# Feed-forward up-projection: per-layer variants of the TensorE instruction stream around the weight projections

A Trainium2 kernel in Tile, reviewed for correctness before it was run.

## The reference

~~~python
import math
import jax, jax.numpy as jnp
from jax import lax
import numpy as np
D_MODEL = 1024
BATCH = 1
SEQ = 256
DEPTH = 4
N_MIXERS = 3
N_HEADS = 16
HEAD_DIM = 64
ATTN_SCALE = HEAD_DIM ** -0.5
BLOCK = 128
NUM_BUCKETS = 32
MAX_DISTANCE = 2048
RMS_EPS = 1e-6
NEG_INF = -1e30
FORCE_SCORE = 1e9
DIL_CONFIGS = ((128, 1), (512, 4), (2048, 16))
N_DIL = len(DIL_CONFIGS)
A_IN = N_DIL * 3 * N_HEADS * HEAD_DIM
B_KV_HEADS = 2
B_WINDOW = 128
B_IN = (N_HEADS + 2 * B_KV_HEADS) * HEAD_DIM
C_KV_HEADS = 2
CMP_BLOCK = 32
CMP_STRIDE = 16
SEL_BLOCK = 64
N_SELECT = 16
C_WINDOW = 512
CMP_HIDDEN = 256
C_IN = N_HEADS * HEAD_DIM + 6 * C_KV_HEADS * HEAD_DIM + 3 * N_HEADS
D_FF = 2816
CONV_WIDTH = 3
N_A = (DEPTH + 2) // 3
N_B = (DEPTH + 1) // 3
N_C = DEPTH // 3
kernel_name = 'hybrid_dilated_sink_nsa_trunk'
def rms_norm(x, g):
    xf = x.astype(jnp.float32)
    y = xf * lax.rsqrt(jnp.mean(xf * xf, axis=-1, keepdims=True) + RMS_EPS)
    return (y * g.astype(jnp.float32)).astype(x.dtype)
def t5_bucket(dist):
    max_exact = NUM_BUCKETS // 2
    d = jnp.maximum(dist, 0)
    df = jnp.maximum(d, 1).astype(jnp.float32)
    large = max_exact + (jnp.log(df / max_exact) / math.log(MAX_DISTANCE / max_exact)
                         * (NUM_BUCKETS - max_exact)).astype(jnp.int32)
    large = jnp.minimum(large, NUM_BUCKETS - 1)
    return jnp.where(d < max_exact, d, large)
def banded_attention(q, k, v, max_dist, stride, table, sinks=None, with_lse=False):
    N, L, H, D = q.shape
    G = k.shape[2]
    R = H // G
    nb = -(-L // BLOCK)
    Lp = nb * BLOCK
    pad = Lp - L
    n_prev = -(-max_dist // BLOCK)
    KB = (n_prev + 1) * BLOCK
    qb = jnp.pad(q, ((0, 0), (0, pad), (0, 0), (0, 0))).reshape(N, nb, BLOCK, G, R, D)
    def band(t):
        tp = jnp.pad(t, ((0, 0), (n_prev * BLOCK, pad), (0, 0), (0, 0)))
        return jnp.concatenate([tp[:, j * BLOCK:j * BLOCK + Lp].reshape(N, nb, BLOCK, G, D)
                                for j in range(n_prev + 1)], axis=2)
    kb, vb = band(k), band(v)
    dist = jnp.arange(BLOCK)[:, None] + n_prev * BLOCK - jnp.arange(KB)[None, :]
    key_pos = (jnp.arange(nb)[:, None, None] - n_prev) * BLOCK + jnp.arange(KB)[None, None, :]
    valid = (dist >= 0) & (dist <= max_dist) & (key_pos >= 0)
    bias = table[t5_bucket(dist * stride)].astype(jnp.float32).transpose(2, 0, 1).reshape(G, R, BLOCK, KB)
    logits = jnp.einsum('nbqgrd,nbkgd->nbgrqk', qb, kb).astype(jnp.float32) * ATTN_SCALE + bias
    logits = jnp.where(valid[None, :, None, None], logits, NEG_INF)
    m = jnp.max(logits, axis=-1, keepdims=True)
    if sinks is not None:
        s = sinks.astype(jnp.float32).reshape(1, 1, G, R, 1, 1)
        m = jnp.maximum(m, s)
    p = jnp.exp(logits - m)
    den = jnp.sum(p, axis=-1, keepdims=True)
    norm = den if sinks is None else den + jnp.exp(s - m)
    out = jnp.einsum('nbgrqk,nbkgd->nbqgrd', (p / norm).astype(v.dtype), vb).reshape(N, Lp, H, D)[:, :L]
    if not with_lse:
        return out
    lse = (m + jnp.log(den))[..., 0].transpose(0, 1, 4, 2, 3).reshape(N, Lp, H)[:, :L]
    return out, lse
def dilated_attention(h, w_in, w_o, table):
    B, S, _ = h.shape
    qkv = (h @ w_in).reshape(B, S, N_DIL, 3, N_HEADS, HEAD_DIM)
    outs, lses = [], []
    for g, (window, dil) in enumerate(DIL_CONFIGS):
        L = S // dil
        def to_strided(t):
            return t.reshape(B, L, dil, N_HEADS, HEAD_DIM).transpose(0, 2, 1, 3, 4).reshape(B * dil, L, N_HEADS, HEAD_DIM)
        q, k, v = (to_strided(qkv[:, :, g, i]) for i in range(3))
        o, lse = banded_attention(q, k, v, window // dil, dil, table, with_lse=True)
        outs.append(o.reshape(B, dil, L, N_HEADS, HEAD_DIM).transpose(0, 2, 1, 3, 4).reshape(B, S, N_HEADS, HEAD_DIM))
        lses.append(lse.reshape(B, dil, L, N_HEADS).transpose(0, 2, 1, 3).reshape(B, S, N_HEADS))
    wts = jax.nn.softmax(jnp.stack(lses, axis=0), axis=0)
    o = outs[0] * wts[0, ..., None].astype(outs[0].dtype)
    for g in range(1, N_DIL):
        o = o + outs[g] * wts[g, ..., None].astype(outs[g].dtype)
    return o.reshape(B, S, N_HEADS * HEAD_DIM) @ w_o
def sink_window_attention(h, w_in, sinks, w_o, table):
    B, S, _ = h.shape
    HQ, HK = N_HEADS * HEAD_DIM, B_KV_HEADS * HEAD_DIM
    qkv = h @ w_in
    q = qkv[..., :HQ].reshape(B, S, N_HEADS, HEAD_DIM)
    k = qkv[..., HQ:HQ + HK].reshape(B, S, B_KV_HEADS, HEAD_DIM)
    v = qkv[..., HQ + HK:].reshape(B, S, B_KV_HEADS, HEAD_DIM)
    o = banded_attention(q, k, v, B_WINDOW - 1, 1, table, sinks=sinks)
    return o.reshape(B, S, HQ) @ w_o
def nsa_attention(h, w_in, cmp_pos, cmp_w1, cmp_w2, w_o, table):
    B, S, _ = h.shape
    G, R = C_KV_HEADS, N_HEADS // C_KV_HEADS
    HQ, HK = N_HEADS * HEAD_DIM, C_KV_HEADS * HEAD_DIM
    proj = h @ w_in
    q = proj[..., :HQ].reshape(B, S, G, R, HEAD_DIM)
    kv = proj[..., HQ:HQ + 6 * HK].reshape(B, S, 6, G, HEAD_DIM)
    gates = jax.nn.sigmoid(proj[..., HQ + 6 * HK:].reshape(B, S, 3, N_HEADS, 1))
    k_c, v_c, k_s, v_s, k_w, v_w = (kv[:, :, i] for i in range(6))
    pos = jnp.arange(S)
    nc = (S - CMP_BLOCK) // CMP_STRIDE + 1
    starts = jnp.arange(nc) * CMP_STRIDE
    idx = starts[:, None] + jnp.arange(CMP_BLOCK)[None, :]
    def compress(t, i):
        blocks = t[:, idx] + cmp_pos[i][None, None, :, None, :]
        flat = blocks.transpose(0, 1, 3, 2, 4).reshape(B, nc, G, CMP_BLOCK * HEAD_DIM)
        return jax.nn.gelu(flat @ cmp_w1[i], approximate=True) @ cmp_w2[i]
    kc, vc = compress(k_c, 0), compress(v_c, 1)
    logits_c = jnp.einsum('bsgrd,bcgd->bgrsc', q, kc).astype(jnp.float32) * ATTN_SCALE
    valid_c = (starts + CMP_BLOCK - 1)[None, :] <= pos[:, None]
    p_c = jax.nn.softmax(jnp.where(valid_c, logits_c, NEG_INF), axis=-1) \
        * jnp.any(valid_c, axis=-1)[:, None].astype(jnp.float32)
    o_c = jnp.einsum('bgrsc,bcgd->bsgrd', p_c.astype(vc.dtype), vc).reshape(B, S, N_HEADS, HEAD_DIM)
    ns = S // SEL_BLOCK
    k_sel = min(N_SELECT, ns)
    blk = jnp.arange(ns)
    overlap = ((starts[:, None] < (blk[None, :] + 1) * SEL_BLOCK)
               & (starts[:, None] + CMP_BLOCK > blk[None, :] * SEL_BLOCK)).astype(jnp.float32)
    imp = jnp.einsum('bgrsc,cj->bsgj', p_c, overlap)
    cur = (pos // SEL_BLOCK)[:, None]
    forced = ((blk[None, :] == 0) | (blk[None, :] == cur) | (blk[None, :] == cur - 1))[:, None, :]
    allowed = (blk[None, :] <= cur)[:, None, :]
    score = jnp.where(forced, FORCE_SCORE, jnp.where(allowed, imp, NEG_INF))
    sel = lax.top_k(score, k_sel)[1]
    nqb = S // BLOCK
    q_blocks = q.reshape(B, nqb, BLOCK, G, R, HEAD_DIM).transpose(1, 0, 2, 3, 4, 5)
    sel_blocks = sel.reshape(B, nqb, BLOCK, G, k_sel).transpose(1, 0, 2, 3, 4)
    pos_blocks = pos.reshape(nqb, BLOCK)
    b_ix = jnp.arange(B)[:, None, None, None]
    g_ix = jnp.arange(G)[None, None, :, None]
    table_g = table.reshape(NUM_BUCKETS, G, R)
    def selected_block(args):
        qb, sb, pb = args
        kpos = (sb[..., None] * SEL_BLOCK + jnp.arange(SEL_BLOCK)).reshape(B, BLOCK, G, k_sel * SEL_BLOCK)
        kg = k_s[b_ix, kpos, g_ix]
        vg = v_s[b_ix, kpos, g_ix]
        dist = pb[None, :, None, None] - kpos
        bias = table_g[t5_bucket(dist), g_ix].astype(jnp.float32).transpose(0, 2, 4, 1, 3)
        lg = jnp.einsum('bqgrd,bqgkd->bgrqk', qb, kg).astype(jnp.float32) * ATTN_SCALE + bias
        lg = jnp.where((dist >= 0).transpose(0, 2, 1, 3)[:, :, None], lg, NEG_INF)
        p = jax.nn.softmax(lg, axis=-1)
        return jnp.einsum('bgrqk,bqgkd->bqgrd', p.astype(vg.dtype), vg)
    o_s = lax.map(selected_block, (q_blocks, sel_blocks, pos_blocks))
    o_s = o_s.transpose(1, 0, 2, 3, 4, 5).reshape(B, S, N_HEADS, HEAD_DIM)
    o_w = banded_attention(q.reshape(B, S, N_HEADS, HEAD_DIM), k_w, v_w, C_WINDOW - 1, 1, table)
    o = gates[:, :, 0] * o_c + gates[:, :, 1] * o_s + gates[:, :, 2] * o_w
    return o.reshape(B, S, HQ) @ w_o
def conv_ffn(h, w_up, conv_w, conv_b, w_down):
    S = h.shape[1]
    u = h @ w_up
    up = jnp.pad(u, ((0, 0), (CONV_WIDTH - 1, 0), (0, 0)))
    c = conv_b + up[:, CONV_WIDTH - 1:] * conv_w[CONV_WIDTH - 1]
    for j in range(CONV_WIDTH - 1):
        c = c + up[:, j:j + S] * conv_w[j]
    gate, val = jnp.split(c, 2, axis=-1)
    return (jax.nn.gelu(gate, approximate=True) * val) @ w_down
def setup_inputs(seed: int = 0) -> dict:
    key = jax.random.key(seed)
    ks = jax.random.split(key, 17)
    HQ = N_HEADS * HEAD_DIM
    def nrm(k, shape, scale):
        return jax.random.normal(k, shape, jnp.float32) * scale
    return {
        'x': nrm(ks[0], (BATCH, SEQ, D_MODEL), 1.0),
        'rel_table': nrm(ks[1], (NUM_BUCKETS, N_HEADS), 0.3),
        'norm_gains': 1.0 + nrm(ks[2], (DEPTH, 4, D_MODEL), 0.05),
        'a_w_in': nrm(ks[3], (N_A, D_MODEL, A_IN), D_MODEL ** -0.5),
        'a_w_o': nrm(ks[4], (N_A, HQ, D_MODEL), HQ ** -0.5),
        'b_w_in': nrm(ks[5], (N_B, D_MODEL, B_IN), D_MODEL ** -0.5),
        'b_sinks': nrm(ks[6], (N_B, N_HEADS), 0.5),
        'b_w_o': nrm(ks[7], (N_B, HQ, D_MODEL), HQ ** -0.5),
        'c_w_in': nrm(ks[8], (N_C, D_MODEL, C_IN), D_MODEL ** -0.5),
        'c_cmp_pos': nrm(ks[9], (N_C, 2, CMP_BLOCK, HEAD_DIM), 0.1),
        'c_cmp_w1': nrm(ks[10], (N_C, 2, CMP_BLOCK * HEAD_DIM, CMP_HIDDEN), (CMP_BLOCK * HEAD_DIM) ** -0.5),
        'c_cmp_w2': nrm(ks[11], (N_C, 2, CMP_HIDDEN, HEAD_DIM), CMP_HIDDEN ** -0.5),
        'c_w_o': nrm(ks[12], (N_C, HQ, D_MODEL), HQ ** -0.5),
        'ffn_w_up': nrm(ks[13], (DEPTH, D_MODEL, 2 * D_FF), D_MODEL ** -0.5),
        'ffn_conv_w': nrm(ks[14], (DEPTH, CONV_WIDTH, 2 * D_FF), 0.5),
        'ffn_conv_b': nrm(ks[15], (DEPTH, 2 * D_FF), 0.01),
        'ffn_w_down': nrm(ks[16], (DEPTH, D_FF, D_MODEL), D_FF ** -0.5),
    }
def reference(x, rel_table, norm_gains, a_w_in, a_w_o, b_w_in, b_sinks, b_w_o,
              c_w_in, c_cmp_pos, c_cmp_w1, c_cmp_w2, c_w_o,
              ffn_w_up, ffn_conv_w, ffn_conv_b, ffn_w_down):
    h = x
    for i in range(DEPTH):
        kind, j = i % N_MIXERS, i // N_MIXERS
        g = norm_gains[i]
        y = rms_norm(h, g[0])
        if kind == 0:
            y = dilated_attention(y, a_w_in[j], a_w_o[j], rel_table)
        elif kind == 1:
            y = sink_window_attention(y, b_w_in[j], b_sinks[j], b_w_o[j], rel_table)
        else:
            y = nsa_attention(y, c_w_in[j], c_cmp_pos[j], c_cmp_w1[j], c_cmp_w2[j], c_w_o[j], rel_table)
        h = h + rms_norm(y, g[1])
        y = conv_ffn(rms_norm(h, g[2]), ffn_w_up[i], ffn_conv_w[i], ffn_conv_b[i], ffn_w_down[i])
        h = h + rms_norm(y, g[3])
    return h
_drawn_inputs = setup_inputs
def setup_inputs(seed=0):
    import zlib
    import numpy as np
    out = dict(_drawn_inputs(seed))
    spreads = {}
    factors = {'ffn_conv_b': 3.01}
    for name, (base, spread) in spreads.items():
        noise = np.random.default_rng([zlib.crc32(name.encode()), seed]).standard_normal(out[name].shape)
        drawn = base * np.exp(spread * noise) if base else spread * noise
        out[name] = __import__('jax').numpy.asarray(drawn.astype(out[name].dtype))
    for name, factor in factors.items():
        out[name] = (out[name] * factor).astype(out[name].dtype)
    return out
~~~

## The kernel before

This version passed the check below.

Parts that the change does not touch are left out, as marked.

~~~python
import math
from contextlib import ExitStack
import numpy as np
import concourse.bass as bass
import concourse.tile as tile
from concourse import mybir
from concourse.masks import make_identity
F32 = mybir.dt.float32
F32R = mybir.dt.float32r
BF16 = mybir.dt.bfloat16
AF = mybir.ActivationFunctionType
ALU = mybir.AluOpType
AX = mybir.AxisListType
PSUM = bass.MemoryType.PSUM
DRAM = bass.MemoryType.DRAM
P = 128
D = 1024
KB = D // P
S = 256
H = 16
HD = 64
NPAIR = H // 2
DEPTH = 4
N_MIXERS = 3
D_FF = 2816
NFF = D_FF // P
NUM_BUCKETS = 32
MAX_DISTANCE = 2048
EPS = 1e-6
BIG = 1e30
DILATIONS = ((128, 1), (512, 4), (2048, 16))
ROW_B, ROW_C, NROW = 1024, 1408, 1792
SCALE = 0.125
UNIT = 1024
U = 1
EVERY = 1
HOLD = 8
AHEAD = 8
ACT_LAG = 3
RAW = 4
ROWS = [slice(0, 64), slice(64, P)]
TILES = [slice(0, P), slice(P, S)]
TURNS = [slice(0, S, 2), slice(1, S, 2)]
WBUFS = 6
TUNED = {'DUPM': 'pool', 'EVC2': '0', 'EVC3': '0', 'CS': 'gg', 'CM': '13', 'BM': '13', 'FREE': '0', 'EVB1': '0', 'EVB4': '0', 'EVC1': '0', 'EVC4': '0', 'EVF': '0', 'BS': 'gv', 'AS': 'vv', 'AEV': '3', 'TAIL': '2', 'CH1': '1', 'CR4': '0', 'CR6': '0', 'BR4': '0', 'BR6': '1', 'XF': '5', 'XA': '4', 'XB': '3', 'XC': '2', 'PFH': '1', 'WARM': '0', 'RG': 'V', 'ORD': '1', 'E1': '3', 'G1': '1', 'X1': '1', 'GATE': 'G', 'CH0': '0', 'CW0': '9', 'CW1': '9', 'PB': '6', 'PTB': '4', 'VHB': '0', 'VHC': '0', 'BPO': '4', 'CPO': '4', 'BLAG': '1', 'CLAG': '1', 'FDB': 'v', 'FDC': 'v', 'FD': 'v', 'FDL': 'v', 'QB': '5', 'VB': '3', 'PA': '6', 'BA': '2', 'AO': '0', 'AQ': '3', 'AV': '0'}
XF = int(TUNED.get("XF", "3"))
XA = int(TUNED.get("XA", "3"))
XB = int(TUNED.get("XB", "3"))
XC = int(TUNED.get("XC", "2"))
def EV(x):
    return int(TUNED.get("EV" + x, "0" if x == "F" else "1"))
BB = int(TUNED.get("BB", "4"))
FREE = int(TUNED.get("FREE", "1"))
TAIL = int(TUNED.get("TAIL", "2"))
ORD = int(TUNED.get("ORD", "1"))
GATE = TUNED.get("GATE", "D")
PB = int(TUNED.get("PB", "8"))
PTB = int(TUNED.get("PTB", "2"))
VB = int(TUNED.get("VB", "3"))
QBUFS = int(TUNED.get("QB", "6"))
def opt(name, default):
    return TUNED.get(name, default)
MIXER = [i % N_MIXERS for i in range(DEPTH)]
# ... lines 64 to 70 left out
def a_units(w_in, w_o):
    HQ = H * HD
    out = []
    def qk(hp):
        for g in range(3):
            for i in range(2):
                c0 = (g * 3 + i) * HQ + hp * P
                out.append(unit_cols(w_in, slice(c0, c0 + P)))
    def v(hp, groups):
        for g in groups:
# ... lines 81 to 95 left out
def b_units(w_in, w_o):
    HQ = H * HD
# ... lines 98 to 102 left out
def c_units(w_in, w1, w_o):
    HQ = H * HD
    kv = [slice(HQ + i * P, HQ + (i + 1) * P) for i in range(6)]
    out = tok_units(w_in[:, np.concatenate([pair_cols(r) for r in range(4)])])
    out += tok_units(np.concatenate([w_in[:, kv[3]], w_in[:, kv[5]]], 1))
    out += [unit_cols(w_in, kv[i]) for i in (0, 1, 2, 4)]
    gate = np.zeros((D, P), w_in.dtype)
    gate[:, : 3 * H] = w_in[:, HQ + 6 * P :]
    out.append(unit_cols(gate, slice(0, P)))
    for i in range(2):
        blocks = w1[i].reshape(16, P, 256)
# ... lines 114 to 118 left out
def ff_units(w_up, w_down):
    out = tok_units(np.concatenate([w_up[:, c : c + P] for c in (0, D_FF, P, D_FF + P)], 1))
    out += tok_units(np.concatenate([w_up[:, c : c + P] for c in (2 * P, D_FF + 2 * P)], 1))
    for i in range(3, NFF):
        out.append(unit_cols(w_up, slice(i * P, (i + 1) * P)))
        out.append(unit_cols(w_up, slice(D_FF + i * P, D_FF + (i + 1) * P)))
    out += [w_down[k * P : (k + 1) * P] for k in range(NFF)]
    return out
# ... lines 127 to 168 left out
    onehot[t5_bucket(np.maximum(dist, 0))[ok], cols[ok]] = 1.0 / SCALE
    onehot[NUM_BUCKETS, ~ok] = -BIG / SCALE
    pos = np.arange(S).reshape(2, P).T
    valid = (16 * np.arange(16) + 31)[None, None] <= pos[:, :, None]
    mask_c = np.where(valid, 0.0, BIG).astype(np.float32)
    mask_c = np.broadcast_to(mask_c[:, :, None], (P, 2, 8, 16)).reshape(P, 256)
    any_c = np.broadcast_to((pos >= 31).astype(np.float32)[:, :, None], (P, 2, 8)).reshape(P, 16)
    slot = (np.arange(P)[:, None] // 16 == np.arange(8)[None]).astype(np.float32)
    return onehot, np.concatenate([mask_c, any_c, slot], 1).copy()
def halves(first, end):
    cut = max(first, end - 2)
    return [(k, h) for k in range(first, cut) for h in range(2)] + [(k, h) for h in range(2) for k in range(cut, end)]
class Trunk:
    def __init__(self, ctx, tc, ins, out, layers):
        self.tc, self.nc, self.ctx, self.ins, self.out, self.layers = tc, tc.nc, ctx, ins, out, layers
        nc = self.nc
        def pool(name, bufs=1, space=None):
            kw = {} if space is None else {"space": space}
            return ctx.enter_context(tc.tile_pool(name=name, bufs=bufs, **kw))
        self.const = pool("const")
        self.work = pool("work")
        self.small = pool("small", 6)
        self.wpool = pool("weights")
        self.dram = pool("scratch", 1, DRAM)
        self.psum = pool("psum", 1, PSUM)
        self.unit = 0
        self.behind = []
        self.marks = []
# ... lines 197 to 201 left out
    def ps_mm(self, name):
        return self.psum.tile([P, 512], F32, tag="mm", bufs=2, name=name)
    def ps_one(self, name):
        return self.psum2.tile([P, 512], F32, tag="one", bufs=2, name=name)
    def ps_big(self, name):
        return self.psum2.tile([P, 2, 512], F32, tag="big", bufs=1, name=name)
    def ps_tr(self, name):
        return self.psum.tile([P, 512], F32, tag="tr", bufs=2, name=name)
    def ps_ot(self, name):
        return self.psum.tile([P, 512], F32, tag="ot", bufs=2, name=name)
    def ps_y(self, t, name):
        if t == 1 and self.two_banks:
            y = self.ps_big(f"y1_{name}")
            return [y[:, i] for i in range(2)]
        return [(self.ps_mm, self.ps_one)[t](f"y{t}_{i}_{name}") for i in range(2)]
    def split(self, hi, lo, src, engine=None, vh=False):
        if vh:
            self.nc.vector.tensor_copy(hi, src)
        else:
            self.nc.scalar.activation(hi, src, AF.Copy)
        (engine or self.nc.vector).tensor_tensor(lo, src, hi.bitcast(F32), op=ALU.subtract)
    def load(self, c):
        raw = self.wpool.tile([P, U * UNIT], F32, tag="raw", bufs=RAW, name=f"raw{c}")
        self.nc.sync.dma_start(raw, self.ins["weights"][c])
        return raw
    def next_unit(self, pool=None):
        nc = self.nc
        u = self.unit
        if u in self.at_unit:
            self.at_unit.pop(u)()
        self.unit += 1
        c, j = divmod(u, U)
        self.behind = [x for x in self.behind if u < x[0] + x[2]]
# ... lines 235 to 241 left out
        hi = pool.tile([P, UNIT], F32R, tag="wh", bufs=bufs, name=f"wh{u}")
        lo = pool.tile([P, UNIT], F32R, tag="wl", bufs=bufs, name=f"wl{u}")
        with ExitStack() as ctx:
            for ins in self.bounds[u]:
                ctx.enter_context(self.tc.issue_after(ins))
            gp = self.pool_every and u % self.pool_every == 0
            vh = self.vhi and u % self.vhi == 0
            raw = self.raw[:, j * UNIT : (j + 1) * UNIT]
            if self.defer is not None:
                nc.scalar.activation(hi, raw, AF.Copy)
                self.defer.append(lambda: nc.vector.tensor_tensor(lo, raw, hi.bitcast(F32), op=ALU.subtract))
            else:
                self.split(hi, lo, raw, nc.gpsimd if gp else None, vh)
        return hi, lo
    def mm3(self, out, lhs, rhs, start, stop):
        lh, ll = lhs
        rh, rl = rhs
        mm = self.nc.tensor.matmul
        mm(out, lh, rh, start=start, stop=False)
        mm(out, lh, rl, start=False, stop=False)
        return mm(out, ll, rh, start=False, stop=stop)
    def setup(self):
        nc, ins = self.nc, self.ins
        self.h = [self.const.tile([P, D], F32, name=f"h{t}") for t in range(2)]
        for i in range(2):
            half = slice(i * 512, (i + 1) * 512)
            nc.sync.dma_start(self.h[0][:, half], ins["x"][:P, half])
        self.att_begin(self.layers[0])
# ... lines 270 to 278 left out
        self.ident = self.const.tile([P, P], F32, name="ident")
        make_identity(nc, self.ident)
        self.neg_half = self.const.tile([P, 1], F32, name="neg_half")
        nc.gpsimd.memset(self.neg_half, -0.5)
        return gain
    def bias_setup(self):
# ... lines 285 to 287 left out
        self.rows = self.dram.tile([H, NROW], F32, name="rows")
        with self.tc.tile_pool(name="setup", bufs=1) as sp:
            onehot = sp.tile([64, NROW], F32, name="onehot")
            nc.sync.dma_start(onehot, ins["onehot"])
            table = sp.tile([64, 32], F32, name="table")
            nc.gpsimd.memset(table, 1.0)
            nc.sync.dma_start(table[:NUM_BUCKETS, :H], ins["rel_table"])
            rows = sp.tile([H, NROW], F32, name="rows_sb")
# ... lines 296 to 306 left out
    def rstd(self, ms, name):
        nc = self.nc
        v = self.small.tile([P, 1], F32, tag="v", name=f"v_{name}")
        nc.vector.tensor_scalar(v, ms[:, 0:1], ms[:, 1:2], EPS, op0=ALU.add, op1=ALU.add)
        r = self.small.tile([P, 1], F32, tag="r", name=f"r_{name}")
        self.p_last = nc.gpsimd.tensor_tensor(r, v, self.neg_half, op=ALU.pow)
        return r
    def gain(self, layer, n, place, queue=None):
        pool, tag, bufs = place
        g = pool.tile([P, D], F32, tag=tag, bufs=bufs, name=f"gain{layer}_{n}")
# ... lines 317 to 319 left out
    def square(self, ms, i, x, name):
        junk = self.work.tile([P, 512], BF16, tag="junk", bufs=1, name=f"junk_{name}_{i}")
        return self.nc.scalar.activation(junk, x, AF.Square, scale=D**-0.5, accum_out=ms[:, i : i + 1])
    def post_norm(self, t, y, g, name):
        nc = self.nc
        ms = self.small.tile([P, 2], F32, tag="ms", name=f"ms_{name}")
        z = self.work.tile([P, 2, 512], F32, tag="z", bufs=2, name=f"z_{name}")
# ... lines 327 to 336 left out
    def pre_norm(self, t, g, name):
        nc = self.nc
        ms = self.small.tile([P, 2], F32, tag="ms", name=f"ms_{name}")
        for i in range(2):
            square = self.square(ms, i, self.h[t][:, i * 512 : (i + 1) * 512], name)
        z = self.work.tile([P, D], F32, tag="z", bufs=2, name=f"z_{name}")
        r = self.rstd(ms, name)
        for i in range(2):
            sl = slice(i * 512, (i + 1) * 512)
            last = nc.vector.scalar_tensor_tensor(z[:, sl], in0=self.h[t][:, sl], scalar=r, in1=g[:, sl], op0=ALU.mult, op1=ALU.mult)
        self.last = (square, last)
        return z
    def transpose_in(self, t, z, yT, name):
        nc = self.nc
        for half in range(2):
            ps = self.ps_tr(f"zT_{name}_{half}")
            for j in range(4):
                k = 4 * half + j
                self.turned = nc.tensor.transpose(ps[:, j * P : (j + 1) * P], z[:, k * P : (k + 1) * P], self.ident)
            src = ps.rearrange("p (k q) -> p k q", k=4)
            dst = [y[:, 4 * half : 4 * half + 4, t * P : (t + 1) * P] for y in yT]
            hi = nc.scalar.activation(dst[0], src, AF.Copy)
            lo = nc.vector.tensor_tensor(dst[1], src, dst[0].bitcast(F32), op=ALU.subtract)
        self.yt_last = hi, lo
        if t == 1:
            self.behind.append((self.unit, [hi.ins, lo.ins], AHEAD))
    def new_yT(self, name):
        return [self.work.tile([P, KB, S], F32R, tag=f"yT{i}", bufs=1, name=f"yT{i}_{name}") for i in range(2)]
    def proj(self, out, yT, unit):
        hi, lo = (u.rearrange("p (k n) -> p k n", k=KB) for u in unit)
        for k in range(KB):
            last = self.mm3(out, (hi[:, k], lo[:, k]), (yT[0][:, k], yT[1][:, k]), k == 0, k == KB - 1)
        return last
    def proj_tok(self, toks, out, yT, units, nk=4):
        for u, unit in enumerate(units):
            hi, lo = (w.rearrange("p (k n) -> p k n", k=nk) for w in unit)
            for k in range(nk):
                kb = u * nk + k
                x = [y[:, kb, toks] for y in yT]
                last = self.mm3(out, x, (hi[:, k], lo[:, k]), kb == 0, kb == len(units) * nk - 1)
        return last
    def early(self, yT, outs, late, more):
        nc = self.nc
        units = [self.next_unit() for _ in range(6)]
        both = [self.ps_ot(f"early{self.unit}_{t}") for t in range(2)]
        for t in range(2):
            if t == 1:
                late()
            self.proj_tok(TILES[t], both[t], yT, units[:4], 2)
            tok = self.work.tile([P, 512], F32, tag="z", bufs=2, name=f"tok{self.unit}_{t}")
            nc.scalar.activation(tok, both[t], AF.Copy)
            last = self.proj_tok(TILES[t], more[:, t * S : (t + 1) * S], yT, units[4:])
            with self.tc.issue_after(last.ins):
                for n in range(4):
                    nc.tensor.transpose(outs[n][:, t * P : (t + 1) * P], tok[:, n * P : (n + 1) * P], self.ident)
    def turn(self, more, n, after):
        nc = self.nc
        tok = self.work.tile([P, 512], F32, tag="z", bufs=2, name=f"tok{self.unit}")
        tok = tok[:, : 2 * n * P].rearrange("p (t n) -> p t n", t=2)
        nc.scalar.activation(tok, more.rearrange("p (t n) -> p t n", t=2)[:, :, : n * P], AF.Copy)
        out = self.ps_tr(f"turn{self.unit}")
        with ExitStack() as ctx:
            if after is not None:
                ctx.enter_context(self.tc.issue_after(after.ins))
            for t in range(2):
                for j in range(n):
                    nc.tensor.transpose(out[:, j * S + t * P : j * S + (t + 1) * P], tok[:, t, j * P : (j + 1) * P], self.ident)
        return out
    def rows_mm(self, y, xT, unit, half, start, stop):
        sl = slice(half * 512, half * 512 + 512)
        return self.mm3(y[half], xT, (unit[0][:, sl], unit[1][:, sl]), start, stop)
    @staticmethod
    def backwards(x):
        ap = [list(a) for a in x.ap]
        return bass.AP(x.tensor, x.offset + ap[-1][1] - 1, ap[:-1] + [[-1, ap[-1][1]]])
    def stats(self, n, name):
        return [self.small.tile([P, n], F32, tag=f"{w}{n}", bufs=6, name=f"{w}_{name}") for w in ("nm", "den")]
# ... lines 414 to 418 left out
    def later(self, mark, n=1):
        self.behind.append((self.unit, [mark.ins], n))
    def scale(self, p, rden, c, more=None, how="v"):
        if how == "a":
# ... lines 423 to 430 left out
    def p_transposed(self, parts, name):
        nc = self.nc
        ps = self.ps_tr(f"pT_{name}")
        for i, x in enumerate(parts):
            nc.tensor.transpose(ps[:, i * P : (i + 1) * P], x, self.ident)
        n = len(parts) * P
        pt = self.att.tile([P, 2, self.pt_cols], F32R, tag="pt", bufs=self.pt_bufs, name=f"pt_{name}")
        self.split(pt[:, 0, :n], pt[:, 1, :n], ps[:, :n])
        return pt
    def pv(self, out, v, parts, name, start, stop):
        mm = self.nc.tensor.matmul
        if not self.padded:
            pt = self.p_transposed(parts, name)
            mm(out, v[0], pt[:, :, :S], start=start, stop=False)
            mm(out[:, :, P:], v[1], pt[:, :, S:], start=False, stop=stop)
            return
        pt = self.padded_t(parts, name)
        for kt in range(2):
            sl = slice(0, S) if kt else slice(S, 2 * S)
            for i in range(2):
                mm(out[:, 0], v[kt], pt[i][:, sl], start=start and kt == 0 and i == 0, stop=stop and kt == 1 and i == 1)
    def padded_t(self, parts, name):
        ps = self.ps_tr(f"pT_{name}")
        for i, x in enumerate((parts[2], parts[0], parts[1])):
            self.nc.tensor.transpose(ps[:, i * P : (i + 1) * P], x, self.ident)
        pt = self.pts[self.n_pt % len(self.pts)]
        self.n_pt += 1
        self.split(pt[0][:, P:], pt[1][:, P:], ps[:, : 3 * P])
        return pt
    def fold(self, o, a, ps, name, how):
        nc = self.nc
        me, other = ROWS[a], ROWS[1 - a]
        if self.padded:
            tmp = self.att.tile([P, S], F32, tag="tmp", bufs=2, name=f"tmp_{name}")
# ... lines 465 to 470 left out
        tmp = self.att.tile([P, 2, S], F32, tag="tmp", bufs=int(opt("TB", "1")), name=f"tmp_{name}")
        nc.scalar.activation(tmp[me, 0], ps[other, 0], AF.Copy)
        nc.vector.tensor_tensor(tmp[me, 0], ps[me, 0], tmp[me, 0], op=ALU.add)
        if a == 0 and how == "v":
            nc.vector.tensor_tensor(o, ps[me, 1], tmp[me, 0], op=ALU.add)
        else:
            nc.scalar.activation(tmp[me, 1], ps[:HD, 1], AF.Copy)
            (nc.vector if how == "v" else nc.gpsimd).tensor_tensor(o, tmp[me, 1], tmp[me, 0], op=ALU.add)
    def att_begin(self, L):
# ... lines 480 to 486 left out
        self.att = self.att_ctx.enter_context(self.tc.tile_pool(name="att", bufs=1))
        self.oT = [self.att.tile([P, NPAIR, S], F32R, name=f"oT{i}") for i in range(2)]
        self.padded = MIXER[L] and opt("PAD" + "ABC"[MIXER[L]], "1") == "1"
        if self.padded:
            self.pts = [[self.att.tile([P, 2 * S], F32R, name=f"pt{n}_{i}") for i in range(2)] for n in range(self.pt_bufs)]
# ... lines 492 to 497 left out
    def p_tiles(self, shapes, name):
        return [self.att.tile([P, *x], F32, tag=f"p{i}", bufs=self.p_bufs, name=f"p{i}_{name}") for i, x in enumerate(shapes)]
    def o_done(self, hp, o, turned=False):
        out = [x[:, hp] for x in self.oT]
        if turned:
# ... lines 503 to 505 left out
    def out_proj(self, name, more, gains=False):
        pool = self.att_ctx.enter_context(self.tc.tile_pool(name="more", bufs=1))
# ... lines 508 to 511 left out
        def fetch(n):
            while len(units) < n:
                units.append(self.next_unit((pool, more) if len(units) >= NPAIR - more else None))
        self.fetch = fetch
        def part(t, k, half):
# ... lines 517 to 524 left out
    def out_done(self, part, y, done, finish):
# ... lines 526 to 528 left out
        for k, half in halves(done, NPAIR):
            last = part(0, k, half)
        finish(0, y)
        for k, half in halves(NPAIR - HOLD, NPAIR):
            with ExitStack() as ctx:
                if k >= FREE:
                    ctx.enter_context(self.tc.issue_after(self.turned.ins if k >= NPAIR - TAIL else last.ins))
                part(1, k, half)
        finish(1, y)
# ... lines 538 to 551 left out
    def mixer_a(self, yT, L, finish, late):
# ... lines 553 to 556 left out
        def proj_qk(hp):
            for g in range(3):
                ps = (self.ps_tr if hp == g == 0 else self.ps_mm)(f"qk{L}_{hp}_{g}")
                for i in range(2):
                    self.proj(ps[:, i * S : (i + 1) * S], yT, self.next_unit())
                qkt[hp, g] = self.stacked(ps)
        def proj_v(jobs, late=None, then=None):
            units = [[self.next_unit() for _ in range(2)] for _ in jobs]
            tiles = [(self.ps_mm, self.ps_mm, self.ps_ot if late else self.ps_mm)[i](f"v{L}_{hp}_{g}") for i, (hp, g) in enumerate(jobs)]
            if late:
# ... lines 567 to 571 left out
            for i, (hp, g) in enumerate(jobs):
# ... lines 573 to 575 left out
                v = att.tile([P, 8, P], F32R, tag="v" if g else "v0", bufs=VB if g else 3, name=f"vt{L}_{hp}_{g}")
# ... lines 577 to 581 left out
        def attend_s(hp):
            for a in range(2):
                name = f"{L}_{hp}_{a}"
                head = 2 * hp + a
                ps = [att.tile([P, 4, P], F32, tag="p", bufs=self.p_bufs, name=f"p{name}_{t}") for t in range(2)]
                nm, den = self.stats(2, name)
                for t in range(2):
                    bias = att.tile([P, 4 * P], F32, tag="bias", bufs=int(opt("BA", "3")), name=f"bias{name}_{t}")
# ... lines 590 to 609 left out
        def pv_near(hp, a, ps):
# ... lines 611 to 614 left out
            pt = pt.rearrange("p h (k t m) -> p h k t m", k=2, t=2)
            nc.tensor.matmul(ps, v[0], pt[:, :, 0], start=True, stop=False)
            nc.tensor.matmul(ps[:, :, :, 64:], v[1], pt[:, :, 1, :, 64:], start=False, stop=False)
        def pv_far(hp, a, ps):
            p = probs.pop((hp, a))
            pt = self.p_transposed([p[t][:, 2 + g] for g in range(2) for t in range(2)], f"{L}_{hp}_{a}_1")
            c = 2 * (hp % 2) + a
            for g in range(2):
                for t in range(2):
                    x = pt[:, :, (2 * g + t) * P : (2 * g + t + 1) * P]
                    nc.tensor.matmul(ps[:, :, t], vt[hp, 1 + g][:, 4 * t + c], x, start=False, stop=g == t == 1)
        def out_tile(hp, a):
            return self.ps_ot(f"ot{L}_{hp}_{a}").rearrange("p (h t m) -> p h t m", h=2, t=2)
        def folded(hp, ots, how):
            o = att.tile([P, S], F32, tag="o", bufs=1, name=f"o{L}_{hp}")
# ... lines 630 to 643 left out
        qkp = qk_ctx.enter_context(self.tc.tile_pool(name="qk", bufs=1))
        self.qks = [qkp.tile([P, 2, 3, S], F32R, name=f"qk{i}") for i in range(QBUFS)]
# ... lines 646 to 725 left out
    def pairs(self, yT, q, attend_s, attend_pv, L, finish, hook=None):
# ... lines 727 to 730 left out
        for r in range(NPAIR):
# ... lines 732 to 736 left out
            X = "BC"[MIXER[L] - 1]
            G = lambda k, d: int(TUNED.get(X + k, d))
# ... lines 739 to 767 left out
    def mixer_b(self, yT, L, finish, late):
# ... lines 769 to 771 left out
        sink = att.tile([P, H], F32, name="sink")
        row = ins["b_sinks"][L // N_MIXERS : L // N_MIXERS + 1]
        nc.sync.dma_start(sink, bass.AP(row.tensor, row.offset, [[0, P], [1, H]]))
        nsink = att.tile([P, H], F32, name="nsink")
        nc.scalar.activation(nsink, sink, AF.Copy, scale=-1.0)
        q = att.tile([P, NPAIR, 2, S], F32R, name="q")
# ... lines 778 to 781 left out
        kd, kl = (att.tile([P, 1, 2, S], F32R, name=x) for x in ("kd", "kl"))
        v = att.tile([P, 2, 2, 2, P], F32R, name="v")
        probs, stats, scores, turns, outs, sums = {}, {}, {}, {}, {}, {}
        def new_p(r):
            stats[r] = self.stats(4, f"{L}_{r}")
            for a in range(2):
                p = att.tile([P, P + S + 2], F32, tag="p", bufs=self.p_bufs, name=f"p{L}_{r}_{a}")
# ... lines 789 to 800 left out
        def soft(r, a):
            head = r + 8 * a
            bias = att.tile([P, 1, S], F32, tag="bias", bufs=BB, name=f"bias{L}_{r}_{a}")
# ... lines 804 to 836 left out
        with self.tc.manual_schedule(engines={mybir.EngineType.PE, mybir.EngineType.DVE, mybir.EngineType.Activation, mybir.EngineType.Pool}):
            nc.scalar.activation(self.small.tile([P, 1], F32, tag="warm", bufs=1, name=f"warm{L}"), self.neg_half, AF.Exp)
# ... lines 839 to 854 left out
            for r in range(NPAIR + 2):
# ... lines 856 to 883 left out
                if r < 3:
                    self.proj(q_sums[2 + (r > 0)][:, (S, 0, S)[r] :][:, :S], yT, ahead.pop(0))
                for k in {NPAIR: (4, 5), NPAIR + 1: (6,)}.get(r, range(max(0, r - 4), r - 3)):
                    for half in range(2):
# ... lines 888 to 890 left out
                if r == 0:
                    ahead.append(self.next_unit())
                elif r <= NPAIR:
                    self.fetch(r)
# ... lines 895 to 897 left out
    def compress(self, att, ps, L, kc, vc, slot):
        nc, ins = self.nc, self.ins
        posT = att.tile([P, 2, 32], F32, name="posT")
        nc.sync.dma_start(posT, ins["cmp_pos"])
        w2 = att.tile([P, 2, 2, P], F32, name="w2")
        nc.sync.dma_start(w2, ins["cmp_w2"])
        cT = att.tile([P, 2, S + 32], F32, name="cT")
        nc.gpsimd.memset(cT[:, :, S:], 0.0)
        nc.scalar.activation(cT[:, :, :S], ps.rearrange("p (a b) -> p a b", a=2), AF.Copy)
        hid = att.tile([32, 2, 256], F32, name="hid")
        for i in range(2):
            xf = att.tile([P, 16, 2, 16], F32, tag="xf", bufs=1, name=f"xf{i}")
            for g in range(2):
                gp = slice(64 * g, 64 * g + 64)
                for jj in range(2):
                    win = cT[gp, i, jj : jj + 2 * 16].rearrange("p (m e) -> p m e", e=2)[:, :, 0:1]
# ... lines 914 to 917 left out
            xs = [att.tile([P, 16, 32], F32R, tag=f"xs{j}", bufs=2, name=f"xs{i}_{j}") for j in range(2)]
            self.split(xs[0], xs[1], xf.rearrange("p m g c -> p m (g c)"))
            ps = self.ps_ot(f"hid{L}_{i}")
            for c in range(4):
                hi, lo = (u.rearrange("p (k n) -> p k n", k=4) for u in self.next_unit())
                for k in range(4):
                    m = 4 * c + k
                    self.mm3(ps[:32, :256], (xs[0][:, m], xs[1][:, m]), (hi[:, k], lo[:, k]), m == 0, m == 15)
            g1 = nc.scalar.activation(hid[:, i], ps[:32, :256], AF.Gelu_apprx_tanh)
        ps = self.ps_tr(f"hidT{L}")
        for i in range(2):
            for k in range(2):
                n = 2 * i + k
                nc.tensor.transpose(ps[:, n * 32 : (n + 1) * 32], hid[:, i, k * P : (k + 1) * P], self.ident[:32, :32])
        hidT = att.tile([P, 2, 32], F32, name="hidT")
        if "T" in GATE: self.first = [nc.vector.tensor_copy(hidT.rearrange("p a b -> p (a b)"), ps[:, :64]), g1]
        else: self.first = [nc.scalar.activation(hidT.rearrange("p a b -> p (a b)"), ps[:, :64], AF.Copy)]
        hidV = att.tile([P, 2, 4, 32], F32, name="hidV")
        for k in range(2):
            src = ps[:, 64 + 32 * k : 96 + 32 * k]
            src = bass.AP(src.tensor, src.offset, [list(src.ap[0]), [0, 4], [1, 32]])
            last = nc.vector.tensor_copy(hidV[:, k], src)
        if "D" in GATE:
            self.first.append(last)
        if "G" in GATE:
            self.first = [g1]
        if "V" in GATE:
            self.first = [last]
        ps = self.ps_ot(f"cmp{L}")
        for k in range(2):
# ... lines 948 to 951 left out
        for g in range(2):
            me, cols = ROWS[g], slice(16 * g, 16 * g + 16)
            nc.scalar.activation(kc[0][:, g, cols], ps[:, cols], AF.Copy)
            nc.vector.tensor_tensor(kc[1][me, g, cols], ps[me, cols], kc[0][me, g, cols].bitcast(F32), op=ALU.subtract)
        vhl = att.tile([P, P], F32R, name="vhl")
# ... lines 957 to 959 left out
    def mixer_c(self, yT, L, finish, late):
# ... lines 961 to 963 left out
        self.cst = att.tile([P, 280], F32, name="cst")
        nc.gpsimd.dma_start(self.cst, ins["masks"])
        slot = self.cst[:, 272:280]
        kc = [att.tile([P, 2, 32], F32R, name=f"kc{i}") for i in range(2)]
        for x in kc:
            nc.gpsimd.memset(x.bitcast(F32), 0.0)
        vc = att.tile([P, 8, P], F32R, name="vc")
        q = att.tile([P, NPAIR, 2, S], F32R, name="q")
# ... lines 972 to 976 left out
        v = att.tile([P, 8, P], F32R, name="v")
# ... lines 978 to 980 left out
        for i in range(2):
            self.proj(cc[:, i * S : (i + 1) * S], yT, self.next_unit())
        ps = self.ps_one(f"kk{L}")
        for i in range(2):
            self.proj(ps[:, i * S : (i + 1) * S], yT, self.next_unit())
        kd, kl = (att.tile([P, 2, 2, S], F32R, name=x) for x in ("kd", "kl"))
        for a in range(2):
            nc.gpsimd.memset(kl[ROWS[1 - a], :, a].bitcast(F32), 0.0)
        self.k_done(kd, kl, ps)
        ps = self.ps_ot(f"g{L}")
        self.proj(ps[:, :S], yT, self.next_unit())
        gT = self.work.tile([P, D], F32, tag="z", bufs=2, name="gT")[:, :S]
        nc.scalar.activation(gT, ps[:, :S], AF.Tanh, scale=0.5)
        ps = self.ps_tr(f"gt{L}")
        for t in range(2):
            nc.tensor.transpose(ps[:, t * P : (t + 1) * P], gT[:, t * P : (t + 1) * P], self.ident)
        gate = att.tile([P, 2, 3 * H], F32, name="gate")
        nc.vector.tensor_scalar(gate, ps[:, :S].rearrange("p (t n) -> p t n", t=2)[:, :, : 3 * H], 0.5, 0.5, op0=ALU.mult, op1=ALU.add)
        self.pool_every = EV("C2")
        with self.tc.tile_pool(name="cmp", bufs=1) as cp:
            self.compress(cp, cc, L, kc, vc, slot)
        flats, pcs, probs = {}, {}, {}
        def compressed(c):
            lT = self.work.tile([P, D], F32, tag="z", bufs=2, name=f"lT{c}")[:, :S]
            for j in range(4):
                r = 4 * c + j
                ps = getattr(self, "ps_" + TUNED.get("LC", "ot"))(f"lc{L}_{r}")
                for a in range(2):
                    nc.tensor.matmul(ps[:32, :S], kc[0][:, a], q[:, r, a], start=a == 0, stop=False)
                    nc.tensor.matmul(ps[:32, :S], kc[1][:, a], q[:, r, a], start=False, stop=a == 1)
                nc.scalar.activation(lT[32 * j : 32 * j + 32], ps[:32, :S], AF.Copy)
            ps = getattr(self, "ps_" + TUNED.get("LT", "tr"))(f"lt{L}_{c}")
            for t in range(2):
                nc.tensor.transpose(ps[:, t * P : (t + 1) * P], lT[:, t * P : (t + 1) * P], self.ident)
            n = att.tile([P, 2, 8, 16], F32, tag="nc", bufs=1, name=f"nc{c}")
            flat = n.rearrange("p t s c -> p (t s c)")
            nc.vector.scalar_tensor_tensor(flat, in0=ps[:, :S], scalar=-SCALE, in1=self.cst[:, :256], op0=ALU.mult, op1=ALU.add)
            n16 = n.rearrange("p t s c -> p (t s) c")
            m = self.small.tile([P, 16], F32, tag="m16", bufs=2, name=f"mc{c}")
# ... lines 1020 to 1023 left out
            den = self.small.tile([P, 16], F32, tag="d16", bufs=2, name=f"dc{c}")
# ... lines 1025 to 1035 left out
        def weights(c):
            flat = flats.pop(c)
            ps = getattr(self, "ps_" + TUNED.get("PC", "tr"))(f"pc{L}_{c}")
            for t in range(2):
                nc.tensor.transpose(ps[:, t * P : (t + 1) * P], flat[:, t * P : (t + 1) * P], self.ident)
            pc = att.tile([P, 2, S], F32R, tag="pc", bufs=2, name=f"pc{c}")
            self.split(pc[:, 0], pc[:, 1], ps[:, :S])
            pcs[c] = pc
        def attend_s(r):
            for a in range(2):
                name = f"{L}_{r}_{a}"
                head = r + 8 * a
                bias = att.tile([P, 1, S], F32, tag="bias", bufs=BB, name=f"bias{name}")
# ... lines 1049 to 1059 left out
                CS = TUNED.get("CS", "vv")
                if "g" in CS:
                    gsel = gate[:, :, H + head : H + head + 1]
                    gsel = bass.AP(gsel.tensor, gsel.offset, [list(gsel.ap[0]), [3 * H, 2], [H, 2]])
                    rg = self.small.tile([P, 4], F32, tag="rg", bufs=4, name=f"rg_{name}")
# ... lines 1065 to 1076 left out
        def attend_pv(r):
            o = att.tile([P, S], F32, tag="o", bufs=1, name=f"o{L}_{r}")
            for a in range(2):
# ... lines 1080 to 1083 left out
                for br in range(2):
                    parts = [pp[0][:, br], pp[1][:, br, :P], pp[1][:, br, P:]]
                    self.pv(ps, [v[:, 4 * k + 2 * br + a] for k in range(2)], parts, f"{name}_{br}", br == 0, False)
                if r // 4 not in pcs:
                    weights(r // 4)
                pc = pcs[r // 4]
                if self.padded:
                    for i in range(2):
                        nc.tensor.matmul(ps[:, 0], vc[:, n], pc[:, i], start=False, stop=i == 1)
                else:
                    nc.tensor.matmul(ps, vc[:, n], pc, start=False, stop=True)
                self.fold(o[ROWS[a]], a, ps, name, opt("FDC", "p"))
            self.o_done(r, o)
        self.pairs(yT, q, attend_s, attend_pv, L, finish, (compressed, weights))
    def ffn(self, yT, L, finish, late):
        nc = self.nc
        with self.tc.tile_pool(name="ffn", bufs=1) as fp:
            cw = fp.tile([P, NFF, 2, 4], F32, name="cw")
            nc.sync.dma_start(cw, self.ins["conv"][L])
            act = [fp.tile([P, NFF, S], F32R, name=f"act{i}") for i in range(2)]
            def activate(i, ps):
                c = fp.tile([P, 2, S], F32, tag="c", bufs=2, name=f"c{L}_{i}")
# ... lines 1106 to 1114 left out
                g = fp.tile([P, S], F32, tag="g", bufs=2, name=f"g{L}_{i}")
                nc.scalar.activation(g, c[:, 0], AF.Gelu_apprx_tanh)
                nc.vector.tensor_tensor(g, g, c[:, 1], op=ALU.mult)
                self.split(act[0][:, i], act[1][:, i], g)
            tiles = [self.ps_mm(f"up{L}_{i}") for i in range(2)]
            more = self.ps_one(f"up{L}_2")
            self.early(yT, [x[:, j * S : (j + 1) * S] for x in tiles for j in range(2)], late, more)
            self.prefetch(fp)
            behind = [(i, tiles[i]) for i in range(2)]
            for i in range(3, NFF):
                ps = (self.ps_tr, self.ps_one, self.ps_ot, self.ps_ot, self.ps_mm, self.ps_mm, self.ps_tr, self.ps_tr)[i - 3 if i < 5 else 2 + (i - 5) % 6](f"up{L}_{i}")
                for j in range(2):
                    last = self.proj(ps[:, j * S : (j + 1) * S], yT, self.next_unit())
                    if i == 3 and j == 0:
                        behind.append((2, self.turn(more, 2, last)))
                behind.append((i, ps))
                while len(behind) > ACT_LAG:
                    activate(*behind.pop(0))
            for x in behind:
                activate(*x)
            y = [self.ps_y(t, f"ff{L}") for t in range(2)]
            def part(t, k, unit, half):
                x = [a[:, k, t * P : (t + 1) * P] for a in act]
                return self.rows_mm(y[t], x, unit, half, k == 0, k == NFF - 1)
            for k in range(NFF - HOLD):
                unit = self.next_unit()
                for t in range(2):
                    for half in range(2):
                        part(t, k, unit, half)
            units = [self.next_unit((fp, XF) if k >= HOLD - XF else None) for k in range(HOLD)]
            for t in range(2):
                with ExitStack() as ctx:
                    if t == 1:
                        ctx.enter_context(self.tc.issue_after(last.ins))
                    for k, half in halves(0, HOLD):
                        if t == 1 and k == HOLD - TAIL and half == 0 and self.turned:
                            ctx.enter_context(self.tc.issue_after(self.turned.ins))
                        last = part(t, NFF - HOLD + k, units[k], half)
                finish(t, y)
    def run(self):
        nc = self.nc
        gain = self.setup()
        state = {}
        def enter(t, L, n):
            if t == 0:
                state["yT"] = self.new_yT(f"{L}_{n}")
            z = self.pre_norm(t, gains[L, n], f"pre{L}_{n}_{t}")
            if t == 0:
                self.transpose_in(0, z, state["yT"], f"{L}_{n}_0")
            return z
        first = self.layers[0]
        gains = {(first, 0): gain}
        z = z_first = [enter(0, first, 0)]
        self.at_unit = {int(TUNED.get("E1", "3")): lambda: z_first.append(enter(1, first, 0))}
        g1 = int(TUNED.get("G1", "1"))
# ... lines 1170 to 1173 left out
        for n, L in enumerate(self.layers):
            for sub in range(2):
# ... lines 1176 to 1184 left out
                z = []
                last = n == len(self.layers) - 1 and sub == 1
                nxt = (L, 2) if sub == 0 else (self.layers[n + 1], 0) if not last else None
                def finish(t, y):
                    self.post_norm(t, y[t], gains[L, 1 + 2 * sub], f"post{L}_{sub}_{t}")
                    self.turned = None
                    if nxt:
                        z.append(enter(t, *nxt))
                        if t == 0:
                            self.behind.append((self.unit + (4 if sub else 2), [x.ins for x in self.last], AHEAD))
                    else:
                        nc.sync.dma_start(self.out[0, t * P : (t + 1) * P], self.h[t])
                self.two_banks = sub == 0 and MIXER[L] == 0
                with self.tc.tile_pool(name=f"psum{L}_{sub}", bufs=1, space=PSUM) as self.psum2:
                    if sub == 1:
# ... lines 1200 to 1224 left out
def kernel(**inputs):
    import concourse.bacc as _bacc
    import concourse.tile as _tile
    from concourse.bass_utils import run_bass_kernel_spmd as _run
    nc = _bacc.Bacc("TRN2", target_bir_lowering=False, num_devices=1)
    arrays, aps = {}, {}
    for name, a in lay_out(inputs).items():
        a = np.ascontiguousarray(a)
        arrays[f"in_{name}_dram"] = a
        aps[name] = nc.dram_tensor(f"in_{name}_dram", a.shape, mybir.dt.from_np(a.dtype), kind="ExternalInput").ap()
    out = nc.dram_tensor("out_0_dram", (1, S, D), F32, kind="ExternalOutput").ap()
# ... lines 1236 to 1240 left out
~~~

## The change

The up-projection loop of the feed-forward block gets a different TensorE stream in each of the four layers, chosen from a small table `CUTS`. In the first two layers, one or two identity transposes are issued into the projection's own PSUM half before its first matmul, so TensorE has work that does not wait for the split weights. In the last two layers the low-order weight matmul of contraction block 1 is issued as two column pieces, cut at 128 or at 64. The three-term product and its accumulation are kept the same, so the result should not move.

~~~diff
--- before.py
+++ after.py
@@ -177,8 +177,9 @@
     return onehot, np.concatenate([mask_c, any_c, slot], 1).copy()
 def halves(first, end):
     cut = max(first, end - 2)
     return [(k, h) for k in range(first, cut) for h in range(2)] + [(k, h) for h in range(2) for k in range(cut, end)]
+CUTS = ((None, 1), (None, 2), (128, 0), (64, 0))
 class Trunk:
     def __init__(self, ctx, tc, ins, out, layers):
         self.tc, self.nc, self.ctx, self.ins, self.out, self.layers = tc, tc.nc, ctx, ins, out, layers
         nc = self.nc
@@ -361,11 +362,18 @@
         if t == 1:
             self.behind.append((self.unit, [hi.ins, lo.ins], AHEAD))
     def new_yT(self, name):
         return [self.work.tile([P, KB, S], F32R, tag=f"yT{i}", bufs=1, name=f"yT{i}_{name}") for i in range(2)]
-    def proj(self, out, yT, unit):
+    def proj(self, out, yT, unit, cut=None):
         hi, lo = (u.rearrange("p (k n) -> p k n", k=KB) for u in unit)
         for k in range(KB):
+            if cut and k == 1:
+                mm = self.nc.tensor.matmul
+                for x in range(2):
+                    mm(out, hi[:, k], yT[x][:, k], start=False, stop=False)
+                for piece in (slice(0, cut), slice(cut, S)):
+                    last = mm(out[:, piece], lo[:, k], yT[0][:, k, piece], start=False, stop=False)
+                continue
             last = self.mm3(out, (hi[:, k], lo[:, k]), (yT[0][:, k], yT[1][:, k]), k == 0, k == KB - 1)
         return last
     def proj_tok(self, toks, out, yT, units, nk=4):
         for u, unit in enumerate(units):
@@ -1123,16 +1131,21 @@
             behind = [(i, tiles[i]) for i in range(2)]
             for i in range(3, NFF):
                 ps = (self.ps_tr, self.ps_one, self.ps_ot, self.ps_ot, self.ps_mm, self.ps_mm, self.ps_tr, self.ps_tr)[i - 3 if i < 5 else 2 + (i - 5) % 6](f"up{L}_{i}")
                 for j in range(2):
-                    last = self.proj(ps[:, j * S : (j + 1) * S], yT, self.next_unit())
+                    cut, lead = CUTS[self.n_ffn % 4] if i % 2 == 0 and j == 0 and i > 4 else (None, 0)
+                    own = ps[:, j * S : (j + 1) * S]
+                    for n in range(lead):
+                        nc.tensor.transpose(own[:, :P], self.ident, self.ident)
+                    last = self.proj(own, yT, self.next_unit(), cut)
                     if i == 3 and j == 0:
                         behind.append((2, self.turn(more, 2, last)))
                 behind.append((i, ps))
                 while len(behind) > ACT_LAG:
                     activate(*behind.pop(0))
             for x in behind:
                 activate(*x)
+            self.n_ffn += 1
             y = [self.ps_y(t, f"ff{L}") for t in range(2)]
             def part(t, k, unit, half):
                 x = [a[:, k, t * P : (t + 1) * P] for a in act]
                 return self.rows_mm(y[t], x, unit, half, k == 0, k == NFF - 1)
@@ -1153,8 +1166,9 @@
                 finish(t, y)
     def run(self):
         nc = self.nc
         gain = self.setup()
+        self.n_ffn = 0
         state = {}
         def enter(t, L, n):
             if t == 0:
                 state["yT"] = self.new_yT(f"{L}_{n}")
~~~

## The check

The check is the build for the chip, then a run in the instruction-level simulator with its race detector on. The run must end, and the outputs must be finite and agree with the reference within bounds. The ways it can end:

A. it passes
B. a data race: two accesses to the same memory (SBUF, PSUM or DRAM) that nothing orders, a PSUM bank conflict among them
C. a semaphore race: a wait that different increments can meet, or an increment or clear that is not ordered with a wait and can change what the wait sees
D. deadlock or hang: instructions wait on each other for ever, whether the build finds the cycle, the simulator stops, or the run times out
E. NaN or inf turns up in an output or on the way
F. wrong values: finite, but they differ from the reference by more than the check allows
G. a read of memory that was never written or still holds another tile's data, or an access out of bounds
H. the build refuses the kernel: no space, an operand or instruction that the hardware rules do not allow, or a check of the builder such as low-precision accumulation
I. the chip stops the program with an error

## The review, before the run

Apart from the table `CUTS` and the counter's start in `run`, the change touches only `ffn` and `proj`. It applies to even `i` from 6 to 20 with `j == 0`, that is, eight projections per layer. `n_ffn` starts at 0 in `run` after `setup()` and grows once per `ffn`, so the four layers take (None,1), (None,2), (128,0) and (64,0).

**Leading transposes, PSUM contents.** `nc.tensor.transpose(own[:, :P], self.ident, self.ident)` writes columns 0–127 of a fresh bank. The projection's k = 0 matmul then has `start=True` over all 256 columns of `own`, so it overwrites the identity and nothing accumulates on it. With `j == 0`, the other half of the bank holds no result yet, so clearing the bank's written bits costs nothing. At `j == 1` there is no lead, so the finished first half is not touched. The zero region is one bank, and every tile here is `[P, 512]` F32, one whole bank.

**Ordering.** The transposes and the matmuls that overwrite them are all on TensorE, whose matmuls complete in program order. Tile also sees the overlapping writes of one tile. `ident` is a constant already used as an operand by every earlier transpose. Both operands being the same tile is only two reads.

**Slots.** The transpose is now the first write of `up{L}_{i}`, so the slot is claimed earlier, but first writes within each tag keep the code's order.
- The tag sequence from i = 5 is ot, ot, mm, mm, tr, tr, repeating, with two buffers each.
- i = 6 takes an ot slot of `early`, freed by the `tok` copy, traced well before.
- i = 8 takes the mm slot of tile 1, activated at the end of trip 4.
- i = 10 takes a tr slot of `turn` or `up_3`, activated at the end of trips 5 and 6.
- i = 12 takes the slot of `up_6`, activated at the end of trip 9.
- i = 20 reuses mm from i = 14, activated at trip 17.

Each release is traced before the new first write. A hoisted transpose can therefore hold only a slot that later code wants, and no cycle forms. The output tiles of `y[0]` use mm after `up_19` and `up_20` are activated, as before.

**Split matmul.** `mm3` issues hi·y0, hi·y1, lo·y0. The new branch issues hi·`yT[0]` and hi·`yT[1]` over 256 columns, then lo·`yT[0]` in pieces. For cut 128 the pieces are 0–127 and 128–255. For cut 64 they are 0–63 and 64–255. Together they cover each column once. Output and moving operand use the same `piece`, and `lo[:, k]` is 128 by 128. The branch is at k = 1 with `start=False`, after k = 0 has set the bits for every column, and the stop is still at k = 7. The order of additions in each column does not change.

**Partial-column accumulation.** This is already used by `pv_near`, `ps[:, :, :, 64:]` with `start=False`, so the written-bits model has seen this pattern.

**Python.** The new loop variable `n` is local to `ffn`. `last` is reassigned at k = 2 and later, so the value given to `turn` and to callers is still the final matmul. Other callers of `proj` use the default `cut=None`.

**Weights and DMA.** `next_unit()` is called the same number of times in the same order. The `wh`/`wl` slots, the `bounds` and the raw loads do not change. No explicit semaphore is added.

**NaN and unwritten reads.** All 256 columns are written by the `start=True` matmul before `activate` reads them, and the identity is finite.

**Least trusted place.** The float32r pieces with 64, 128 or 192 moving columns deserve the least trust. The visible float32r matmuls all move at least 256, so a builder rule on narrow ones would show up first here. No page states such a rule; the widths are even and their offsets are whole words. The PSUM page's limit is an upper one of 512 columns per matmul. A speed cost is possible, but it is not part of the check.

Chances: A 93%, B 1%, C 0.5%, D 1.5%, E 0.3%, F 1.2%, G 0.5%, H 1.7%, I 0.3%.

Forecast: A

## The result

The version passed the check. It also gave the right result on a Trainium2 chip.

## Which parts matter

Each of these was run through the same check:

- the change without its part at lines 1127 to 1127 (from `last = self.proj(ps[:, j * S : (j + 1) * S], yT, self.next_unit())`) of the kernel before: passed the check

## Why

The change adds one or two TensorE transposes before some projections and splits one weight matmul by columns. The version passed, and it gave the right result on a chip. Four places carried the risk.

**The identity left in PSUM.** `nc.tensor.transpose(own[:, :P], self.ident, self.ident)` fills columns 0–127 of the half about to be accumulated. `proj` then begins with `self.mm3(..., k == 0, k == KB - 1)`. At k = 0 its first matmul has `start=True` over all 256 columns, so it overwrites the identity. The Trainium skill's page "PSUM — Partial Sum Buffer" says such a matmul clears the accumulate bits of its bank and overwrites. It also says matmuls run in program order on TensorE. Issued after `proj`, the transposes would have replaced finished sums. Issued between k = 0 and k = 1, they would have destroyed the first partial sum. On a chip both are wrong values; not run.

**The other half of the bank.** The lead applies only where `j == 0`, before anything in that tile is finished. The `j == 1` projection already clears the bank's bits with its own `start=True` in the earlier kernel. That is harmless because the first half has no more accumulation to come.

**The split product.** `mm3` issues hi·y0, hi·y1, lo·y0. The new branch issues the two full-width hi terms, then lo·y0 over `slice(0, cut)` and `slice(cut, S)`. With S = 256 the widths are 128 and 128, or 64 and 192, so each column is added once and in the same order. `piece` indexes both `out` and `yT[0]`. The branch sits at k = 1 with `start=False`, after k = 0 has set every column's bit. The stop stays at k = 7. A `start=True` on either piece would have cleared the whole bank's bits and lost partial sums; not run.

**Slots.** The lead makes a transpose the tile's first write, so it can claim the PSUM slot earlier.
- The code activates tile i − 3 at the end of trip i, since `while len(behind) > ACT_LAG` keeps three tiles waiting.
- From trip 5 each tag returns every six trips, with two buffers. The tile that held the slot was therefore written six trips earlier and activated three trips earlier, in code order.
- The first trips with a lead, i = 6, 8 and 10, take the slots of `both` in `early`, of `tiles`, and of `turn` or `up_3`, which are also read before in code order.

A lead therefore waits only for readers that stand before it. A lag of six or more would have put a slot's last reader after the next writer; that is the form in which a deadlock could appear, not run.

**What the runs settle.** Taking out the part at line 1127 removes both the transposes and the `cut` argument. The table and the counter remain, but the instruction stream is that of the earlier kernel, and it passed as expected. That run does not separate the lead from the split. Each alone is not run. Whether either variant changes the speed is not shown.

## On a chip

A simulator pass leaves open the chip's own accumulate bits and real timing; the Trainium skill's page "PSUM — Partial Sum Buffer" says the chip raises no error when one group's start clears another's bits. Here that is covered by the code, where the `j == 0` half of a tile has finished accumulating before the `j == 1` half's `start=True`, and by the result shown, since the version was also right on a Trainium2 chip. Nothing shown gives its speed.

## The review in hindsight

The forecast was right. The deciding step was to place the new transposes against `start=True` at k = 0, and then to list the three terms of `mm3` beside the new branch with the real column ranges. The slot count also holds: the review counted five of the eight trips with a lead, and the same lag of three closes i = 14, 16 and 18.

It named the narrow float32r pieces as the least trusted place. That was a fair doubt, because the float32r matmuls visible elsewhere move at least 256 columns, and no page gave a lower limit. The build accepted widths of 64, 128 and 192, and the values were right.

One point was left thin. The transposes read `self.ident` alone and stand before `self.next_unit()` in code order, so they do not depend on the weight split that follows them. That closes one more way a wait could have formed.

## What to carry to other kernels

When extra TensorE work writes into a PSUM tile before its accumulation, check that the first real matmul has the start flag over every column the extra work touched, and that no unfinished accumulation shares the bank. When a matmul is split by columns, check that the pieces cover each column once, index output and moving operand alike, and carry no misplaced stop and no start, except that a split of the group's opening matmul needs start on the piece issued first and not on a later one. When a new instruction becomes a tile's first write, count the slot's last reader again in code order.
